# A change to a kernel

A Trainium2 kernel in raw Bass. Each change is traced through the code before it is run; then its result is given, and at the end why.

## The inputs

From the reference program:

~~~python
D_MODEL = 1024
BATCH = 1
SEQ = 256
DEPTH = 1
RET_HEADS = 4
RET_DK = 256
RET_DV = 512
RET_CHUNK = 128
RET_QK_W = RET_HEADS * RET_DK
RET_V_W = RET_HEADS * RET_DV
ATT_GROUPS = ((128, 1), (512, 4), (2048, 16))
N_ATT_GROUPS = len(ATT_GROUPS)
ATT_HEADS_PER_GROUP = 4
ATT_HEAD_DIM = 128
ATT_GROUP_W = ATT_HEADS_PER_GROUP * ATT_HEAD_DIM
N_ATT_HEADS = N_ATT_GROUPS * ATT_HEADS_PER_GROUP
REL_BUCKETS = 32
REL_MAX_DIST = 2048
D_FF = 4 * D_MODEL
N_BRANCHES = 2
RMS_EPS = 1e-6
GN_EPS = 1e-5
ROPE_BASE = 10000.0
IN_SIZES = ([RET_QK_W, RET_QK_W, RET_V_W, RET_V_W]
            + [ATT_GROUP_W] * (3 * N_ATT_GROUPS)
            + [D_MODEL] * N_BRANCHES)
IN_COLS = sum(IN_SIZES)
IN_OFFSETS = [sum(IN_SIZES[:i + 1]) for i in range(len(IN_SIZES) - 1)]
DEPTH_2 = 2
MLA_HEADS = 8
MLA_NOPE = 64
MLA_ROPE = 32
MLA_V = 64
MLA_Q_RANK = 256
MLA_KV_RANK = 128
Q_BLOCK = 128
POS_MAX_OFFSET = 4096
MLSTM_HEADS = 4
MLSTM_DH = 64
MLSTM_CHUNK = 64
M_INIT = -1e30
TOP_K = 2
def setup_inputs(seed=0):
    out = dict(first_inputs(seed))
    for name, value in second_inputs(seed + 1).items():
        if name != "x":
            out[name + "_2"] = value
    return out
def setup_inputs(seed=0):
    import zlib
    import numpy as np
    out = dict(_drawn_inputs(seed))
    spreads = {}
    factors = {'norm1_g': 3.435,
     'ret_gn_g': 5.767,
     'ret_gn_b': 5.675,
     'norm2_g': 2.747,
     'mla_q_norm_2': 8.0,
     'mla_kv_norm_2': 8.0,
     'mlstm_norm_2': 8.0,
     'ssd_conv_b_2': 8.0,
     'ssd_d_2': 8.0,
     'ssd_norm_2': 6.902,
     'router_group_b_2': 8.0,
     'router_expert_b_2': 7.161}
    for name, (base, spread) in spreads.items():
        noise = np.random.default_rng([zlib.crc32(name.encode()), seed]).standard_normal(out[name].shape)
        drawn = base * np.exp(spread * noise) if base else spread * noise
        out[name] = __import__('jax').numpy.asarray(drawn.astype(out[name].dtype))
    for name, factor in factors.items():
        out[name] = (out[name] * factor).astype(out[name].dtype)
    return out
~~~

## The kernel

This version passes the check below. Parts that the changes do not touch are left out, as marked.

~~~python
from contextlib import ExitStack
import concourse.bass as bass
import numpy as np
from concourse import mybir
F32 = mybir.dt.float32
F32R = mybir.dt.float32r
I32 = mybir.dt.int32
ALU = mybir.AluOpType
ACT = mybir.ActivationFunctionType
AX = mybir.AxisListType
P = 128
S = 256
TOK = S // P
D = 1024
KC = D // P
NT = 512
RH, RDK, RDV = 4, 256, 512
GROUPS = ((128, 1), (512, 4), (2048, 16))
AH, ADH = 4, 128
N_AH = len(GROUPS) * AH
BUCKETS, MAX_DIST = 32, 2048
FF_TILES = 4096 // NT
# ... lines 23 to 30 left out
EXPERTS, EGROUPS, EPG = 16, 4, 4
# ... lines 32 to 38 left out
PIECE = 2
UP = 4
N_RET_IN = 12
N_ATT_IN = 9
N_GATE = 4
U_RET_IN = 0
U_ATT_FIRST = U_RET_IN + N_RET_IN * UP
# ... lines 46 to 53 left out
N_ADA = len(ADA_ORDER)
U_MIX = 16 * 6
QUARTERS = 4
QC = KC // QUARTERS
# ... lines 58 to 64 stand in the diff
def hidden_hi(e, q):
    return 4 * (e - 1) + 2 * q + 2
def hidden_read(e, q):
    return 6 * (e - 1) + 3 * q + 1
# ... lines 69 to 73 left out
PRE = 3
# ... lines 75 to 85 left out
ORDER = (1, 0, 2, 3)
# ... lines 87 to 89 left out
E_PIECES = 6 // PIECE
# ... lines 91 to 122 left out
ROUTER = KC * (EGROUPS + EXPERTS)
ROW2 = {}
_at = 0
for _n, _w in (("ln1_g", D), ("ln1_b", D), ("ln2_g", D), ("ln2_b", D), ("q_norm", 256), ("kv_norm", 128),
# ... lines 127 to 131 left out
LN_ROWS = 4 * D
# ... lines 133 to 141 left out
def head_at(p, after):
    q = p - after
    g, h = q // PER_GROUP, q % PER_GROUP // 2
    return g * AH + h if q >= 0 and q % 2 == 0 and g < len(GROUPS) and h < AH else None
def first_unit(j, u):
    return U_RET_IN + PRE * u + j
def ret_tile_end(j):
    return first_unit(j, UP - 1) + 1 if j < PRE else U_RET_IN + (j + 1) * UP
def of_dve(n):
    return sum(k < n for k in DVE_LO)
# ... lines 152 to 155 left out
def program(nc, A):
    ctx = ExitStack()
    with ctx:
# ... lines 159 to 162 left out
        def sem(name):
            return ctx.enter_context(nc.semaphore(name))
# ... lines 165 to 172 left out
        x_sb = sb("x_sb", [P, TOK, D])
        mod = sb("mod", [P, 6 * D])
        ident = sb("ident", [P, P])
        with nc.sbuf_tensor("arena", [P, 20480], F32) as arena:
# ... lines 177 to 179 left out
        sm = sb("sm", [P, 896])
        pos_i = sb("pos_i", [P, TOK], I32)
        og_i = sb("og_i", [P, EGROUPS + 1], I32)
        G = pb("G", [P, 2, NT])
        AC = pb("AC", [P, 4, NT])
        T = pb("T", [P, 2, NT])
        AC_tok = AC[:, :, :].rearrange("p (t c) n -> p t (c n)", t=TOK)
# ... lines 187 to 194 stand in the diff
        ident_loaded = sem("ident_loaded")
        cst_loaded = sem("cst_loaded")
        pos_loaded = sem("pos_loaded")
        lo_ready = sem("lo_ready")
# ... lines 199 to 215 left out
        c_ready = sem("c_ready")
# ... lines 217 to 219 left out
        bias_stored = sem("bias_stored")
# ... lines 221 to 228 left out
        rel_loaded = [sem("rel_loaded%d" % g) for g in range(len(GROUPS))]
# ... lines 230 to 281 left out
        scale_sum = sem("scale_sum")
# ... lines 283 to 339 left out
        sinR = arena[:, 20224:20480].rearrange("p (t n) -> p t n", t=TOK)
        quarter_home = [w_raw[:, a:a + PIECE, :].rearrange("p u n -> p (u n)") for a in (4, 6)]
        quarter_home += [arena[:, a:a + PIECE * UNIT] for a in (12288, 14336, 7680, 9728, 1536, 3584)]
# ... lines 343 to 349 stand in the diff
        tab = sm[0:BUCKETS + 1, 480:480 + N_AH]
        row_banks = [AC[0:AH, 1 + g, :] for g in range(len(GROUPS))]
        bias_vec = arena[0:AH, 6144:7680].rearrange("p (g n) -> p g n", g=len(GROUPS))
        h_sb = arena[:, 3072:5120].rearrange("p (t n) -> p t n", t=TOK)
# ... lines 354 to 360 stand in the diff
            return aqkT[j // 3 % 2][:, 4 * (j % 3):4 * (j % 3) + 4, :].rearrange("p (b x) s -> p b (x s)", b=2)
        rel = [W[:, 0:1536], mod[:, 0:1536], arena[:, 18432:19968]]
        rel = [r.rearrange("p (h n) -> p h n", h=AH) for r in rel]
        a_e = arena[:, 9 * 1024:9 * 1024 + 768].rearrange("p (b n) -> p b n", b=2)
        a_eT = [W[:, 1536:1920], mod[:, 1536:1920]]
# ... lines 366 to 385 left out
        row2 = {n: mod[:, a:b] for n, (a, b) in ROW2.items()}
        V2 = mod[:, ROWS2 + 8:ROWS2 + 8 + 1024].rearrange("p (t n) -> p t n", t=TOK)
# ... lines 388 to 415 left out
        xk_hi, xk_lo = [arena_r[:, a:a + TOK * D].rearrange("p (t n) -> p t n", t=TOK) for a in (10240, 10240 + TOK * D)]
# ... lines 417 to 437 left out
        SP = sm[:, 708:740].rearrange("p (t n) -> p t n", t=TOK)
# ... lines 439 to 460 left out
        def spans(d):
            return ((0, 0, S), (1, P, S)) if d == 0 else ((0, 0, P), (1, 0, S))
        def done(n):
# ... lines 464 to 471 stand in the diff
            def piece(at, s):
                src = A["w_stream"][at] if isinstance(at, int) else A["w_stream"][bass.ds(at, 1), :, :].rearrange("o p n -> p (o n)")
                sp.dma_start(w_raw[:, s * PIECE:(s + 1) * PIECE, :].rearrange("p u n -> p (u n)"), src).then_inc(raw_landed[s], 16)
            def lows_done(n):
                if n <= U_JOINED:
                    sp.wait_ge(lo_ready, n - of_dve(n))
                    if of_dve(n):
                        sp.wait_ge(lo_dve, of_dve(n))
# ... lines 480 to 493 stand in the diff
            def quarter(q):
                for h in range(2):
                    sp.dma_start(quarter_home[2 * q + h], A["w_stream"][2 * q + h]).then_inc(quarter_landed[2 * (q % 2) + h], 16)
# ... lines 497 to 503 stand in the diff
            piece(3 * n_ring, 0)
            sp.wait_ge(ada_used, 2 * KC)
            quarter(3)
            lows_done(2 * PIECE)
            piece(3 * n_ring + 1, 1)
            sp.dma_start(arena[:, 19968:20480], A["const1"][:, 1536:2048]).then_inc(cst_loaded, 16)
            sp.wait_ge(ada_used, KC)
            piece(3 * n_ring - 1, n_ring - 1)
            sp.dma_start(inv_row, A["inv_freq"].partition_broadcast(P)).then_inc(pos_loaded, 16)
            sp.dma_start(pos_i[:, :], A["pos_col"]).then_inc(pos_loaded, 16)
            for r in range(1, U_MIX // (RAW - PIECE)):
                for s in range(2 if r == 1 else 0, n_ring):
                    if s == n_ring - 1:
                        sp.wait_ge(ada_used, ADA_FIRST + PIECE * r)
# ... lines 518 to 520 left out
                if r == 2:
                    sp.dma_start(arena[:, 18432:19968], A["const1"][:, 0:1536]).then_inc(decay_loaded, 16)
            for s in range(n_ring):
                if s == n_ring - 1:
                    sp.wait_ge(ada_used, ADA_FIRST + (N_ADA - 2) * KC)
                else:
                    sp.wait_ge(lo_ready, U_MIX - (RAW - PIECE) + PIECE * (s + 1))
                piece((U_MIX // RAW + N_ADA) * n_ring + s, s)
            with sp.Fori(U_MIX // RAW + 1, U_LAYERS // RAW) as i:
                for s in range(n_ring):
                    sp.wait_ge(lo_ready, i * RAW + PIECE * (s + 1) - RAW)
                    piece(i * n_ring + (N_ADA * n_ring + s), s)
            def expert_piece(at, s):
                src = A["w_expert"][bass.ds(at, 1), :, :].rearrange("o p n -> p (o n)")
                sp.dma_start(w_raw[:, s * PIECE:(s + 1) * PIECE, :].rearrange("p u n -> p (u n)"), src).then_inc(raw_landed[s], 16)
            for l in range(LAYERS):
                n = l * L_UNITS + U_LAYERS
                with sp.Fori(0, L_MOE // RAW) as i:
                    for s in range(n_ring):
                        sp.wait_ge(lo_ready, i * RAW + n + (PIECE * (s + 1) - RAW))
                        piece(i * n_ring + l * (L_MOE // PIECE) + (U_LAYERS // PIECE + N_ADA * n_ring + s), s)
                def row_of(at):
                    return sp.value_load(og_i[0:1, at:at + 1], min_val=0, max_val=(EGROUPS - 1) * EPG * E_PIECES)
                def first_units(at):
                    for u, done_sem in enumerate((unit_landed, raw_landed[0])):
                        src = A["w_expert"][bass.ds(at, 1), :, u * UNIT:(u + 1) * UNIT].rearrange("o p n -> p (o n)")
                        sp.dma_start(w_raw[:, u, :], src).then_inc(done_sem, 16)
                sp.wait_ge(og_ready, 2 * l + 1)
                row = {DOUBLE: row_of(EGROUPS)}
                p = 0
                for v in range(-1, VISITS):
                    for u, j in ([(v + 1, 0), (v + 1, 1)] if v + 1 < VISITS else []) + ([(v, 2)] if v >= 0 else []):
                        if u == 1 and j == 0:
                            sp.wait_ge(og_ready, 2 * l + 2)
                        if ORDER[u % EPG] not in row:
                            row[ORDER[u % EPG]] = row_of(ORDER[u % EPG])
                        sp.wait_ge(lo_ready, n + (L_MOE + PIECE * (p + 1) - RAW))
                        at = row[ORDER[u % EPG]] + (l * (EXPERTS * E_PIECES) + u // EPG * E_PIECES + j)
                        if p == 0:
                            first_units(at)
                        else:
                            expert_piece(at, p % n_ring)
                        p += 1
            for t in range(TOK):
                for b in range(HALVES):
                    cols = slice(b * NT, (b + 1) * NT)
                    sp.wait_ge(x_ready, HALVES * (LAYERS * TOK + t) + b + 1)
                    sp.dma_start(A["out"][0, t * P:(t + 1) * P, cols], x_sb[:, t, cols]).then_inc(out_stored, 16)
            sp.wait_ge(out_stored, 16 * TOK * HALVES)
        @block.gpsimd
        def _(pool):
            pool.memset(mod[:, 2 * D:], 0.0).then_inc(mod_cleared_b, 1)
            def lo(n, k, width):
                raw = raw_slot(n + k) if isinstance(n, int) else k % RAW
                pool.wait_ge(hi_ready, n + (k + 1))
                for a in range(0, UNIT, width):
                    cols = slice(a, a + width)
                    i = pool.tensor_tensor(w_lo[:, k % SLOTS, cols], w_raw[:, raw, cols],
                                           w_hi[:, k % SLOTS, cols].bitcast(F32), ALU.subtract)
# ... lines 580 to 584 left out
            for g in range(len(GROUPS)):
                pool.tensor_copy(onehot_r[:, g, :], onehot[:, g, :]).then_inc(onehot_round, 1)
            for k in range(U_MIX):
                if k not in DVE_LO:
# ... lines 589 to 619 left out
        def _(act):
            def hi(n, k):
# ... lines 622 to 625 left out
                act.wait_ge(raw_landed[raw // PIECE], landed)
# ... lines 627 to 655 left out
            def square(at, t, c):
                act.wait_ge(res_ready, at + HALVES * t + c + 1)
                act.activation(h_sb[:, t, c * NT:(c + 1) * NT], x_sb[:, t, c * NT:(c + 1) * NT], ACT.Square,
# ... lines 659 to 675 left out
            def mod_rows(i):
                act.wait_ge(mod_sum, i - 1)
                v = ADA_ORDER[i]
                act.activation(mod[:, v * D:(v + 1) * D].rearrange("p (b n) -> p b n", b=2), G[:, :, :], ACT.Copy).then_inc(mod_out, 1)
            act.dma_start(onehot, A["onehot"]).then_inc(bias_in_loaded, 16)
            act.dma_start(tab[0:BUCKETS, :], A["rel_bias"]).then_inc(bias_in_loaded, 16)
            act.wait_ge(mod_cleared_b, 1)
            act.dma_start(mod[0:1, 2 * D:], A["b_ada"][:, 2 * D:]).then_inc(ada_b2_loaded, 16)
            act.wait_ge(c_loaded, 16)
            act.activation(csil, ccol, ACT.Silu).then_inc(c_ready, 1)
# ... lines 686 to 693 left out
            def turned_quarter(q):
                act.wait_ge(h_turned, q + 1)
                act.activation(xT_hi[:, QC * q:QC * (q + 1), :], h_full.rearrange("p (c n) -> p c n", n=S), ACT.Copy).then_inc(t_hi, 1)
            his(U_RET_IN, U_RET_IN + 1)
            turned_quarter(0)
            his(U_RET_IN + 1, U_RET_IN + 2)
            for g in range(len(GROUPS)):
                act.wait_ge(bias_row, g + 1)
                act.activation(bias_vec[:, g, :], row_banks[g], ACT.Copy).then_inc(bias_rows_out, 1)
            his(U_RET_IN + 2, U_RET_IN + PRE + 2)
            for q in range(1, QUARTERS):
# ... lines 705 to 713 stand in the diff
                def turned(q, tk):
                    act.wait_ge(rqk_ready, 2 * q + tk + 1)
                    act.activation(qkT[:, 4 * q:4 * (q + 1), tk * P:(tk + 1) * P],
                                   T[:, tk, :].rearrange("p (c n) -> p c n", n=P), ACT.Copy).then_inc(rqk_out, 1)
                last = U_RET_IN + UP * (j + 2)
                his(U_RET_IN + max(UP * (j + 1) + early, PRE * UP - 1), last - 1)
                if len(copies) > TOK:
                    for q, tk in copies[:TOK]:
# ... lines 722 to 727 stand in the diff
                for q, tk in copies[-TOK:]:
                    turned(q, tk)
                if 6 <= j < 6 + RH:
                    h = j - 6
                    act.wait_ge(ro_ready, h + 1)
                    act.activation(tile(h), AC[:, 2:4, :], ACT.Copy).then_inc(ro_out, 1)
                    his(U_RET_IN + UP * (j + 2), U_RET_IN + UP * (j + 2) + 1)
                    root(R_GN + h, sm[:, 32 + 2 * h:34 + 2 * h])
                if 8 <= j < N_RET_IN:
# ... lines 737 to 743 stand in the diff
                    return
                flat = A["rel_scratch"].rearrange("h p n -> h (p n)")[g * AH:(g + 1) * AH, :]
                for t, (c0, n) in enumerate(((0, P), (P, S))):
                    a = S - 1 - t * P
# ... lines 748 to 751 left out
            for p in range(-UP, N_POS):
# ... lines 753 to 764 left out
                if k is not None:
                    g, h = k // AH, k % AH
# ... lines 767 to 769 left out
                    if k == N_AH - 1:
# ... lines 771 to 777 left out
            act.wait_ge(ao_ready, N_AH)
            act.dma_start(norm2_row, A["norm2_g"].partition_broadcast(P)).then_inc(norm2_loaded, 16)
# ... lines 780 to 796 left out
            act.dma_start(arena[:, 17024:17664], A["const2"]).then_inc(cst2_loaded, 16)
            act.dma_start(sel, A["row_select"]).then_inc(cst2_loaded, 16)
            act.dma_start(slot_iota, A["slot_iota"].partition_broadcast(P)).then_inc(cst2_loaded, 16)
            act.wait_ge(h_ready, 2 * HALVES * TOK)
            act.dma_start(row2["ln2_g"], A["norm_f_g"].partition_broadcast(P)).then_inc(normf_loaded, 16)
            act.dma_start(mod[:, LN_ROWS:ROWS2], A["rows2"][0, LN_ROWS:ROWS2].partition_broadcast(P)).then_inc(rows_loaded, 16)
            act.dma_start(cvw, A["conv_col"][0]).then_inc(rows_loaded, 16)
# ... lines 804 to 819 left out
            act.activation(alpha_i[:, :], ident[:, :], ACT.Copy, scale=ALPHA)
# ... lines 821 to 828 left out
            for l in range(LAYERS):
# ... lines 830 to 845 left out
                act.dma_start(mod[:, 0:LN_ROWS], A["rows2"][l, 0:LN_ROWS].partition_broadcast(P))\
# ... lines 847 to 890 left out
                for p in range(N_POS2 + 1):
# ... lines 892 to 928 left out
                    if p == 8:
                        act.wait_ge(unit_used, n + done(L_REST + 2 * UP))
                        act.activation(P2[:, :, 3 * NT:4 * NT], AC[:, 0:2, :], ACT.Copy).then_inc(g_free, 1)
# ... lines 932 to 997 left out
                def gathered(q):
                    act.wait_ge(t_ready, t + (LT_MOE + q + 1))
                    for c in (2 * q, 2 * q + 1):
                        cols = AC[:, q, c % 2 * S:(c % 2 + 1) * S]
# ... lines 1002 to 1004 left out
                def first_hi():
# ... lines 1006 to 1008 left out
                    for w, done_sem in ((slice(0, NT), half_hi), (slice(NT, UNIT), hi_ready)):
# ... lines 1010 to 1021 left out
                act.dma_start(cvw, A["conv_col"][l + 1]).then_inc(rows_loaded, 16)
# ... lines 1023 to 1070 left out
        def _(pe):
# ... lines 1072 to 1119 left out
            def keep_busy(out, count):
                for k in range(count):
                    pe.matmul(out[:, 0:P], ident[:, :], ident[:, :], start=True, stop=True)
            def turn_x(n, t, src, ready, at, busy=(0, 0)):
                for b in range(2):
# ... lines 1125 to 1127 left out
                    pe.wait_ge(ready, at + b + 1)
# ... lines 1129 to 1147 left out
            def down_step(n, k, c, y, t, banks, first, last, y_hi=yT_hi, y_lo=yT_lo):
# ... lines 1149 to 1151 left out
                for j in banks:
                    w = slice(j * NT, (j + 1) * NT)
                    i = mm3(AC[:, 2 * t + j, :], y_hi[:, y, t * P:(t + 1) * P], y_lo[:, y, t * P:(t + 1) * P],
                            w_hi[:, s, w], w_lo[:, s, w], first, last)
                return i
            def down(n, k, nch, first, last, c0=0, y_hi=yT_hi, y_lo=yT_lo):
                for c in range(nch):
                    for t in range(TOK):
                        i = down_step(n, k, c, c0 + c, t, (0, 1), first and c == 0, last and c == nch - 1, y_hi, y_lo)
# ... lines 1161 to 1187 left out
            def turn(n, src, nch):
                for t in range(TOK):
                    if not (isinstance(n, int) and n < TOK):
                        pe.wait_ge(t_lo, n + t - 1)
                    for c in range(nch):
                        i = pe.transpose(T[:, t, c * P:(c + 1) * P], src[:, t, c * P:(c + 1) * P], ident[:, :])
# ... lines 1194 to 1212 left out
            def hidden_up(e):
                for u in range(UP):
# ... lines 1215 to 1222 left out
                    for c in range(KC):
                        w = slice(c * P, (c + 1) * P)
# ... lines 1225 to 1228 left out
            def bias_rows_of(g):
                pe.wait_ge(onehot_round, g + 1)
                for half_tab in (tab_hi, tab_lo):
                    i = pe.matmul(row_banks[g], half_tab[:, g * AH:(g + 1) * AH], onehot_r[:, g, :],
                                  start=half_tab is tab_hi, stop=half_tab is tab_lo)
                i.then_inc(bias_row, 1)
            def mod_sums(i):
# ... lines 1236 to 1239 left out
                for b in range(2):
                    k = pe.matmul(G[:, b, :], ones_col.to_broadcast([P, P]), mod[:, v * D + b * NT:v * D + (b + 1) * NT], start=True, stop=True)
                k.then_inc(mod_sum, 1)
            def quarter_turn(q):
                for i in range(QC):
                    for t in range(TOK):
                        c = QC * q + i
                        o = pe.transpose(turn_bank(q)[:, i * S + t * P:i * S + (t + 1) * P], xs[:, t, c * P:(c + 1) * P], ident[:, :])
                o.then_inc(t_ready, 1)
            def quarter_sums(q):
                pe.wait_ge(ada_summed, q + 1)
                for i in range(2 * QC):
                    o = pe.matmul(sum_cols(q)[:, i:i + 1], mod1[:, q, i * P:(i + 1) * P], ones_col, start=True, stop=True)
# ... lines 1253 to 1262 stand in the diff
                    pe.wait_ge(rope_done, j + 1)
                    if n >= 2:
                        pe.wait_ge(rqk_out, n - 1)
                    for c in range(4):
                        i = pe.transpose(T[:, tk, c * P:(c + 1) * P], tile(j)[:, tk, c * P:(c + 1) * P], ident[:, :])
# ... lines 1268 to 1285 left out
            pre_banks = (G, AC[:, 0:2, :], AC[:, 2:4, :])
            for u in range(QUARTERS):
                pe.wait_ge(t_lo, T_H1 + u + 1)
                for j in range(PRE):
# ... lines 1290 to 1303 stand in the diff
            for j in range(PRE - 1, N_RET_IN):
                if j >= PRE:
                    if j < 10:
                        pe.wait_ge(g_free, G_CREDIT + (j - 1 if j != 4 else 2))
                    else:
                        pe.wait_ge(rg_gated, j - 9)
                    up(0, U_RET_IN + j * UP, (G, AC)[j % 2])
# ... lines 1311 to 1329 left out
            def att_scores(k):
                h, qk = k % AH, aqkT[k // AH % 2]
                pe.wait_ge(g_free, G_CREDIT + M_ATT_IN + 3 * (k // AH) + 2)
                if k >= 1:
                    pe.wait_ge(as_out, k)
                pe.matmul(AC[:, 2, 0:P], qk[:, h, 0:P], qk[:, AH + h, 0:P], start=True, stop=True)
                pe.matmul(AC[:, 2, P:384], qk[:, h, P:S], qk[:, AH + h, :], start=True, stop=True).then_inc(as_ready, 1)
            def att_turn(k):
# ... lines 1338 to 1341 left out
                for c in range(3):
                    i = pe.transpose(T[:, b, c * P:(c + 1) * P], a_e[:, b, c * P:(c + 1) * P], ident[:, :])
                i.then_inc(aeT_ready, 1)
            def att_values(k):
                b, v = k % 2, tile(3 * (k // AH) + 2)[:, :, k % AH * ADH:(k % AH + 1) * ADH]
                pe.wait_ge(g_free, G_CREDIT + M_ATT_IN + 3 * (k // AH) + 3)
# ... lines 1348 to 1370 left out
            pe.wait_ge(ao_out, N_AH)
# ... lines 1372 to 1384 left out
            keep_busy(T[:, 0, :], 15)
# ... lines 1386 to 1403 left out
            for l in range(LAYERS):
# ... lines 1405 to 1627 left out
                def router_biases(c0, c1):
                    raw = raw_slot(n + L_ROUTER)
                    pe.wait_ge(raw_landed[raw // PIECE], (raw_round(n + L_ROUTER) + 1) * 16)
                    for c in range(c0, c1):
                        at = ROUTER + KC + c
# ... lines 1633 to 1748 left out
                for i_t in range(2):
                    for t in range(TOK):
                        pe.transpose(T[:, 1, i_t * S + t * P:i_t * S + (t + 1) * P], hot[:, t, i_t * P:(i_t + 1) * P].bitcast(F32), ident[:, :])
# ... lines 1752 to 1765 left out
                def add_rows(t, c):
                    if l == LAYERS - 1:
                        pe.matmul(AC[:, 2 * t + c, :], alpha_i[:, :], x_sb[:, t, c * NT:(c + 1) * NT], start=False, stop=False)
# ... lines 1769 to 1774 left out
                for j in range(2):
                    for c in range(2):
# ... lines 1777 to 1779 left out
                        w = slice(j * NT, (j + 1) * NT)
# ... lines 1781 to 1794 left out
        def _(dve):
            dep = dve.drain
            def lo(n, dst_hi, dst_lo, c0, nch):
                for t in range(TOK):
                    dve.wait_ge(t_hi, n + t + 1)
                    s = slice(t * P, (t + 1) * P)
# ... lines 1801 to 1805 left out
            def lo_x_half(n, t, b):
                dve.wait_ge(t_hi, n + b + 1)
                chunks, s = slice(4 * b, 4 * b + 4), slice(t * P, (t + 1) * P)
# ... lines 1809 to 1816 left out
            def rstd(n, ap, scale, eps, meanwhile=None):
                dep()
                dve.tensor_scalar(ap, ap, scale, eps, ALU.mult, ALU.add).then_inc(var_ready, 1)
                if meanwhile:
                    meanwhile()
                dve.wait_ge(std_ready, n + 1)
                dve.reciprocal(ap, ap)
                dep()
            def half(c):
                return slice(c * NT, (c + 1) * NT)
# ... lines 1827 to 1833 left out
            def rms_var(at, t):
                dve.wait_ge(sumsq_ready, at + HALVES * (t + 1))
                dve.tensor_tensor(var[t], ssq[:, HALVES * t:HALVES * t + 1], ssq[:, HALVES * t + 1:HALVES * t + 2], ALU.add)
                dep()
                dve.tensor_scalar(var[t], var[t], 1.0 / D, 1e-6, ALU.mult, ALU.add).then_inc(var_ready, 1)
# ... lines 1839 to 1842 left out
            def wide(row, t=TOK):
                return row.unsqueeze(1).to_broadcast([P, t, row.shape[1]])
# ... lines 1845 to 1847 left out
            def norm_scale(sc, A1, g_loaded):
                dve.wait_ge(g_loaded, 16)
                dve.scalar_tensor_tensor(A1, mod[:, sc * D:(sc + 1) * D], 1.0, A1, ALU.add, ALU.mult)
# ... lines 1851 to 1853 left out
            def shifted(t, c, sh, src):
                dve.tensor_tensor(h_sb[:, t, half(c)], src, mod[:, sh * D + c * NT:sh * D + (c + 1) * NT], ALU.add).then_inc(h_ready, 1)
            def dve_lo(i):
# ... lines 1857 to 1869 stand in the diff
                m = mod[:, v * D:(v + 1) * D]
                for s in range(s0, s1):
                    q = (i * KC + s) // PIECE - 2 * (RAW // PIECE)
                    raw = RAW - PIECE + s % PIECE
                    dve.wait_ge(raw_landed[raw // PIECE], 16 * (q + 2))
                    dve.scalar_tensor_tensor(m, w_raw[:, raw, :], csil[:, s:s + 1], m, ALU.mult, ALU.add).then_inc(ada_used, 1)
# ... lines 1876 to 1882 stand in the diff
            for k in range(4):
                dve.memset(wt4[:, k:k + 1], 4.0 - k)
                dve.memset(tie[:, k:k + 1], 3.0 - k)
# ... lines 1886 to 1888 left out
            dep()
            dve.wait_ge(bias_in_loaded, 32)
            dve.tensor_copy(tab_hi, tab)
# ... lines 1892 to 1925 stand in the diff
                dve.wait_ge(unit_used, done(ret_tile_end(j)))
                x = tile(j).rearrange("p t (h x n) -> p t h x n", h=2, x=2)
                raw = (G, AC[:, 0:2, :], AC[:, 2:4, :], AC[:, 0:2, :])[j].rearrange("p t (h x n) -> p t h x n", h=2, x=2)
# ... lines 1929 to 1931 left out
                c, s = [r.unsqueeze(2).to_broadcast([P, TOK, 2, P]) for r in (cosR, sinR)]
# ... lines 1933 to 1940 left out
            def ret_in_tile(j):
                read_tile(tile(j), (G, AC)[j % 2], done(U_RET_IN + (j + 1) * UP))
# ... lines 1943 to 1947 left out
            def group_norm(h):
                o, cols = tile(h), slice(h * RDV, (h + 1) * RDV)
# ... lines 1950 to 1959 left out
                rstd(R_GN + h, sd, 1.0, 1e-5)
# ... lines 1961 to 1964 left out
                dve.tensor_tensor(o, o, wide(mod[:, cols]), ALU.mult)
                dep()
                dve.tensor_tensor(o, o, wide(W[:, cols]), ALU.add)
# ... lines 1968 to 1982 left out
            ret_in_tile(4)
            ret_in_tile(5)
            dve.wait_ge(decay_loaded, 16)
# ... lines 1986 to 1992 stand in the diff
            ret_in_tile(7)
            ada_piece(5)
            group_norm(1)
# ... lines 1996 to 2008 left out
            dve.memset(sm[:, 893:894], 0.0).then_inc(lo_ready, len(DVE_LO))
# ... lines 2010 to 2021 left out
            for p in range(-UP, N_POS):
# ... lines 2023 to 2031 left out
                if k is not None:
                    g, h = k // AH, k % AH
# ... lines 2034 to 2052 left out
            dve.tensor_tensor(adiff.rearrange("p (g n) -> p g n", g=3), amx.rearrange("p (g n) -> p g n", g=3),
                              aM.unsqueeze(1).to_broadcast([P, 3, 8]), ALU.subtract).then_inc(lse_diff, 1)
# ... lines 2055 to 2061 left out
            dve.tensor_tensor(afac.rearrange("p (g n) -> p g n", g=3), afac.rearrange("p (g n) -> p g n", g=3),
                              aD.unsqueeze(1).to_broadcast([P, 3, 8]), ALU.mult)
            dep()
            dve.wait_ge(ao_out, N_AH)
            for g in range(3):
                for h in range(AH):
                    for t in range(TOK):
                        k = (g * AH + h) * 2 + t
# ... lines 2070 to 2169 left out
            def normed(n, t, g, b, out_sem, meanwhile=None, src=x_sb):
# ... lines 2171 to 2223 left out
            for l in range(LAYERS):
# ... lines 2225 to 2270 left out
                rope(qh[:, :, :, NOPE:NOPE + hr], qh[:, :, :, NOPE + hr:QD], t1, t2,
                     *[v.unsqueeze(2).to_broadcast([P, TOK, MH, hr]) for v in (cosM, sinM)]).then_inc(q_ready, 1)
# ... lines 2273 to 2279 left out
                dve.tensor_copy(KF.rearrange("p t (h d) -> p t h d", d=QD)[:, :, :, NOPE:QD],
                                kr.unsqueeze(2).to_broadcast([P, TOK, MH, ROPE])).then_inc(kv_ready, 1)
# ... lines 2282 to 2322 left out
                def mla_out(h):
# ... lines 2324 to 2326 left out
                    dve.tensor_tensor(HB[:, :, h * MV:(h + 1) * MV], AC[:, 3, 0:2 * MV].rearrange("p (t n) -> p t n", t=TOK),
                                      mrden[:, 2 * h:2 * h + 2].unsqueeze(2).to_broadcast([P, TOK, MV]), ALU.mult).then_inc(mo_out, 1)
# ... lines 2329 to 2428 left out
                dve.wait_ge(raw_landed[raw // PIECE], (raw_round(n + L_ROUTER) + 1) * 16)
                dve.tensor_copy(sm[:, 336:336 + 2 * KC], w_raw[:, raw, ROUTER:ROUTER + 2 * KC])
                dve.tensor_tensor(w_raw[:, raw, SCALED:SCALED + ROUTER].rearrange("p (c n) -> p c n", c=KC),
                                  w_raw[:, raw, 0:ROUTER].rearrange("p (c n) -> p c n", c=KC),
                                  w_raw[:, raw, ROUTER:ROUTER + KC].unsqueeze(2).to_broadcast([P, KC, ROUTER // KC]), ALU.mult).then_inc(router_scaled, 1)
# ... lines 2434 to 2546 left out
                for q in range(UP):
# ... lines 2548 to 2550 left out
                    if q == 0:
                        k = L_MOE
                        for w, in_sem, in_n, out_sem in ((slice(0, NT), half_hi, l + 1, half_lo), (slice(NT, UNIT), hi_ready, n + (k + 1), lo_ready)):
# ... lines 2554 to 2557 left out
                    if q == 2:
# ... lines 2559 to 2571 left out
                        dve.tensor_tensor(comb, r_o.unsqueeze(3).to_broadcast([P, TOK, EGROUPS, EPG]),
                                          r_1.unsqueeze(2).to_broadcast([P, TOK, EGROUPS, EPG]), ALU.mult).then_inc(route_in, 1)
# ... lines 2574 to 2578 left out
                def visit_hidden(v):
# ... lines 2580 to 2583 left out
                    at = ORDER[v % EPG] * EPG + v // EPG
# ... lines 2585 to 2661 left out
def weight_stream(a):
    w_in = up_units(a["w_in"][0])
    for j in range(N_ATT_IN):
        if turned_tile(j):
            at = (N_RET_IN + j) * UP
            w_in[at:at + UP] = turned_units(a["w_in"][0][:, (N_RET_IN + j) * NT:(N_RET_IN + j + 1) * NT])
    order = sorted(range(PRE * UP), key=lambda k: first_unit(k // UP, k % UP))
    w_in = np.concatenate([w_in[order], w_in[PRE * UP:]], axis=0)
    parts = [w_in[:U_RET_OUT], down_units(a["w_ret_out"][0]), w_in[U_RET_OUT:], down_units(a["w_att_out"][0]), down_units(a["w_o"][0])]
    ff1 = np.concatenate([up_units(a["w_ff1"][0][:, 0:NT]), turned_units(a["w_ff1"][0][:, NT:])], axis=0).reshape(FF_TILES, UP, P, UNIT)
    ff2 = down_units(a["w_ff2"][0]).reshape(FF_TILES, 4, P, UNIT)
    parts += ffn_units(ff1, ff2)
    for l in range(LAYERS):
        w = a["w_in_2"][l]
        at, sizes = {}, (("cq", 256), ("ckv", 128), ("kr", 32), ("mq", 256), ("mk", 256), ("mv", 256), ("mo", 256),
                         ("mg", 16), ("z", 256), ("xbc", XBC), ("dt", 8))
        c = 0
        for name, n in sizes:
            at[name] = w[:, c:c + n]
            c += n
        first = padded(np.concatenate([at[k] for k in ("cq", "ckv", "kr", "mg", "dt")], axis=1), NT)
        rest = np.concatenate([at[k] for k in ("xbc", "z", "mq", "mk", "mv", "mo")], axis=1)
        tiles = up_units(np.concatenate([first, rest], axis=1))
        parts.append(tiles[:2 * UP])
        parts.append(a["mla_w_ukv_2"][l].reshape(1, P, UNIT))
        parts.append(padded(a["mla_w_uq_2"][l].reshape(2, P, MH * QD), UNIT))
        parts.append(tiles[2 * UP:])
        parts.append(down_units(a["w_out_2"][l]))
        we = a["router_expert_w_2"][l].transpose(1, 0, 2).reshape(D, EXPERTS)
        router = np.concatenate([a["router_group_w_2"][l], we], axis=1)
        affine = np.concatenate([a[k][l].reshape(KC, P).T for k in ("ln1_g_2", "ln1_b_2")], axis=1)
        router = np.concatenate([router.reshape(KC, P, -1).transpose(1, 0, 2).reshape(P, -1), affine], axis=1)
        parts.append(padded(router[None], UNIT))
    units = np.concatenate(parts, axis=0).reshape(-1, RAW, P, UNIT)
    ada = a["w_ada"][0].reshape(KC, P, N_ADA, D).transpose(2, 0, 1, 3)[list(ADA_ORDER)]
    quarters = a["w_ada"][0].reshape(KC, P, N_ADA, QUARTERS, QC * P)[:, :, 0:2].transpose(3, 0, 1, 2, 4)
    quarters = quarters.reshape(QUARTERS, KC // 2, 2, P, QW).transpose(0, 1, 3, 2, 4).reshape(-1, KC, P, UNIT)
    ada = np.concatenate([quarters, ada[2:]], axis=0)
    units, ada = units.reshape(-1, PIECE, P, UNIT), ada.reshape(-1, PIECE, P, D)
    first, n_first = 2 * RAW // PIECE, U_MIX // PIECE
    mixed = np.concatenate([units[:n_first].reshape(-1, RAW // PIECE - 1, PIECE, P, UNIT), ada[first:, None]], axis=1)
    units = np.concatenate([ada[:first], mixed.reshape(-1, PIECE, P, UNIT), units[n_first:]], axis=0)
    return by_piece(units)
def by_piece(units):
    return np.ascontiguousarray(units.reshape(-1, PIECE, P, UNIT).transpose(0, 2, 1, 3)).reshape(-1, P, PIECE * UNIT)
def expert_pieces(a):
    parts = []
    for l in range(LAYERS):
        both = np.concatenate([a["expert_w_gate_2"][l], a["expert_w_up_2"][l]], axis=2)
        for w, down in zip(both, a["expert_w_down_2"][l]):
            parts += [up_units(w), down_units(down)]
    return by_piece(np.concatenate(parts, axis=0))
# ... lines 2714 to 2719 left out
def shape_constants():
# ... lines 2721 to 2725 left out
    decay = np.concatenate([dec, dec[:, :, 0:P]], axis=2).transpose(1, 0, 2).reshape(P, -1).astype(f)
# ... lines 2727 to 2729 left out
    by_p = lambda v: v.reshape(TOK, P, half).transpose(1, 0, 2).reshape(P, -1).astype(f)
    const1 = np.concatenate([decay, by_p(np.cos(ang)), by_p(np.sin(ang))], axis=1)
    onehot = np.zeros((BUCKETS + 1, len(GROUPS), NT), f)
    for g, (win, dil) in enumerate(GROUPS):
        for c in range(NT):
# ... lines 2735 to 2741 left out
    const2 = np.concatenate([tri_f, tri_b, np.ones((P, P), f), mask_f, mask_b], axis=1)
    select = np.zeros((P, 16), f)
    for at in (0, ROW_LO):
        for c in range(4):
            select[at + c, c] = -1.0
            select[at + ROW_B + c, 4 + c] = -1.0
        for c in range(8):
            select[at + 4 + c, 8 + c] = 1.0
    hr = ROPE // 2
    inv_freq = f(10000.0) ** (-np.arange(0, ROPE, 2, dtype=f) / f(ROPE))
    return {"identity": np.eye(P, dtype=f), "const1": const1, "onehot": onehot.reshape(BUCKETS + 1, -1), "const2": const2,
            "row_select": select, "inv_freq": inv_freq.astype(f).reshape(hr)}
def kernel(**inputs):
# ... lines 2755 to 2757 left out
    arrays = shape_constants()
    arrays["w_stream"] = weight_stream(a)
    arrays["w_expert"] = expert_pieces(a)
    arrays["slot_iota"] = np.arange(1, S + 1, dtype=np.float32)
    arrays["c_col"] = a["c"].reshape(KC, P).T
    arrays["x"] = a["x"]
# ... lines 2764 to 2770 stand in the diff
    rows = [np.concatenate([a[n][l].reshape(-1) for n in
                            ("ln1_g_2", "ln1_b_2", "ln2_g_2", "ln2_b_2", "mla_q_norm_2", "mla_kv_norm_2", "mlstm_gate_bias_2",
                             "ssd_dt_bias_2", "ssd_a_log_2", "ssd_d_2", "ssd_norm_2", "mlstm_norm_2", "router_group_b_2",
                             "router_expert_b_2")]) for l in range(LAYERS)]
    arrays["rows2"] = np.stack(rows + rows[-1:])
    conv = [np.concatenate([a["ssd_conv_w_2"][l].T.reshape(XBC_CH, P, CONV).transpose(1, 0, 2).reshape(P, -1),
                            a["ssd_conv_b_2"][l].reshape(XBC_CH, P).T], axis=1) for l in range(LAYERS)]
    arrays["conv_col"] = np.stack(conv + conv[-1:])
    arrays = {n: np.ascontiguousarray(v) for n, v in arrays.items()}
    nc = bacc.Bacc("TRN2", target_bir_lowering=False, num_devices=1)
    A = {n: nc.dram_tensor(n, v.shape, mybir.dt.from_np(v.dtype), kind="ExternalInput").ap() for n, v in arrays.items()}
    A["rel_scratch"] = nc.dram_tensor("rel_scratch", (N_AH, P + 1, NT), F32, kind="Internal").ap()
    A["out"] = nc.dram_tensor("out", a["x"].shape, F32, kind="ExternalOutput").ap()
    program(nc, A)
    r = run_bass_kernel_spmd(nc, [arrays], core_ids=[0])
    return r.results[0]["out"]
~~~

## The check

Each version is built for the chip and then run in the instruction-level simulator with its race detector on. The run must end, and the outputs must be finite and agree with the reference within bounds. A version can fail by a data race, a semaphore race, a deadlock, NaN or inf, wrong values, a read of memory that it has not written, or a refusal by the build. The simulator fills memory that was never written with NaN and refuses most reads of bytes that still belong to an earlier tile.

## Change 1, to the kernel above

~~~diff
--- before.py
+++ after.py
@@ -58,7 +58,8 @@
 QW = 2 * QC * P
 ADA_FIRST = QUARTERS * KC
 N_SUMMED = QUARTERS - 2
-DVE_LO = [U_RET_IN, U_RET_IN + 10] + [U_RET_IN + UP * j - 1 for j in (11, 12, 13)]
+PE_SUM = KC - 1
+DVE_LO = [U_RET_IN + 10, U_RET_IN + 11] + [U_RET_IN + UP * j - 1 for j in (11, 12, 13)]
 U_JOINED = U_ATT_FIRST + UP
 def half_out(e, q):
     return 4 * (e - 1) + 2 * q + 1
@@ -187,8 +188,6 @@
         quarter_landed = [sem("quarter_landed%d" % q) for q in range(2 * 2)]
         raw_landed = [sem("raw_landed%d" % s) for s in range(RAW // PIECE)]
         c_loaded = sem("c_loaded")
-        mod_cleared_a = sem("mod_cleared_a")
-        ada_b_loaded = sem("ada_b_loaded")
         ada_used = sem("ada_used")
         x_loaded = sem("x_loaded")
         rstd_done = sem("rstd_done")
@@ -343,7 +342,8 @@
         mod1 = mod[:, 0:QUARTERS * QW].rearrange("p (q n) -> p q n", q=QUARTERS)
         xs = W.rearrange("p (t n) -> p t n", t=TOK)
         h_full = arena[:, 11776:12288]
-        a_col, s_col, g_col = [sm[:, a:a + KC] for a in (336, 344, 352)]
+        ccol, g_col, a_col = [sm[:, a:a + KC] for a in (336, 344, 208)]
+        b_col = sm[:, 352:352 + 2 * KC]
         onehot = arena[0:BUCKETS + 1, 0:1536].rearrange("p (g n) -> p g n", g=len(GROUPS))
         onehot_r = arena_r[0:BUCKETS + 1, 18432:19968].rearrange("p (g n) -> p g n", g=len(GROUPS))
         tab_hi, tab_lo = [arena_r[0:BUCKETS + 1, a:a + N_AH] for a in (5632, 5632 + N_AH)]
@@ -354,7 +354,7 @@
         ones_col = sm[:, 894:895]
         norm2_row = arena[:, 12288:13312]
         var = [sm[:, 16 + t:17 + t] for t in range(TOK)]
-        ccol, csil = sm[:, 0:8], sm[:, 8:16]
+        csil = sm[:, 8:16]
         ssq = sm[:, 200:204]
         aqkT = [qkT[:, 8 * b:8 * b + 8, :] for b in range(2)]
         def turned_home(j):
@@ -464,8 +464,10 @@
             return n + SLOTS
         def turn_bank(q):
             return T[:, q % 2, :]
+        def sum_bank(q):
+            return T[:, (q + 1) % 2, :]
         def sum_cols(q):
-            return T[:, (q + 1) % 2, 0:2 * QC]
+            return sum_bank(q)[:, 0:2 * QC]
         turned_at = {2: (0,), 3: (1,), 4: (2, 3)}
         @block.sync
         def _(sp):
@@ -480,14 +482,11 @@
                 else:
                     sp.wait_ge(lo_ready, n)
             n_ring = RAW // PIECE
-            sp.dma_start(ccol, A["c_col"]).then_inc(c_loaded, 16)
+            sp.dma_start(sm[:, 336:336 + 4 * KC], A["c_col"]).then_inc(c_loaded, 16)
             sp.dma_start(x_sb[:, :, :], A["x"].rearrange("b (t p) d -> p (b t) d", p=P)).then_inc(x_loaded, 16)
+            sp.dma_start(ident[:, :], A["identity"]).then_inc(ident_loaded, 16)
             piece(0, 2)
-            sp.wait_ge(mod_cleared_a, 1)
-            sp.dma_start(mod[0:1, 0:2 * D], A["b_ada"][:, 0:2 * D]).then_inc(ada_b_loaded, 16)
             piece(1, 3)
-            sp.dma_start(g_col, A["norm1_g"]).then_inc(ident_loaded, 16)
-            sp.dma_start(ident[:, :], A["identity"]).then_inc(ident_loaded, 16)
             def first_units(s):
                 for u in range(PIECE):
                     sp.dma_start(w_raw[:, s * PIECE + u, :], A["w_stream"][2 * n_ring + s][:, u * UNIT:(u + 1) * UNIT]).then_inc(raw_landed[s], 16)
@@ -497,7 +496,7 @@
             first_units(0)
             first_units(1)
             quarter(1)
-            sp.wait_ge(ada_used, KC // 2)
+            sp.wait_ge(ada_used, KC // 2 + 1)
             piece(2 * n_ring + 2, 2)
             quarter(2)
             lows_done(PIECE)
@@ -705,9 +704,7 @@
                 turned_quarter(q)
                 his(U_RET_IN + PRE * q + 2, U_RET_IN + min(PRE * (q + 1) + 2, PRE * UP - 1))
             act.wait_ge(bias_rows_out, len(GROUPS))
-            for g in range(len(GROUPS)):
-                act.dma_start(A["rel_scratch"][g * AH:(g + 1) * AH, 0:P, :],
-                              bias_vec[:, g, :].unsqueeze(1).to_broadcast([AH, P, NT])).then_inc(bias_stored, 16)
+            act.dma_start(A["rel_scratch"][:, P, :].rearrange("(g h) n -> h g n", h=AH), bias_vec).then_inc(bias_stored, 16)
             for j in range(1, N_RET_IN + 1):
                 early = 1 if 7 <= j < 7 + RH else 0
                 copies = [(q, tk) for q in turned_at.get(j, ()) for tk in range(TOK)]
@@ -722,6 +719,8 @@
                         turned(q, tk)
                 his(last - 1, last)
                 if j == 5:
+                    act.wait_ge(bias_stored, 16)
+                    act.dma_start(A["rel_scratch"][:, 0:P, :], A["rel_scratch"][:, P:P + 1, :].to_broadcast([N_AH, P, NT])).then_inc(bias_stored, 16)
                     act.wait_ge(t_lo, T_H1 + QUARTERS)
                     act.dma_start(mod[:, 0:2048], A["gn_g"].partition_broadcast(P)).then_inc(gn_loaded, 16)
                     act.dma_start(W, A["gn_b"].partition_broadcast(P)).then_inc(gn_loaded, 16)
@@ -737,7 +736,7 @@
                     act.wait_ge(unit_used, done(U_RET_IN + UP * (j + 1)))
                     act.activation(tile(j), (G, AC)[j % 2][:, 0:2, :], ACT.Silu).then_inc(rg_gated, 1)
             act.wait_ge(y_ready, RH)
-            act.wait_ge(bias_stored, 16 * len(GROUPS))
+            act.wait_ge(bias_stored, 32)
             def load_bias(q):
                 g = q // 2
                 if q % 2 or g >= len(GROUPS):
@@ -1253,10 +1252,20 @@
                 o.then_inc(scale_sum, 1)
             for g in range(len(GROUPS)):
                 bias_rows_of(g)
-            pe.wait_ge(ident_loaded, 32)
+            pe.wait_ge(ident_loaded, 16)
+            keep_busy(G[:, 0, :], 7)
+            pe.wait_ge(c_ready, 1)
+            pe.wait_ge(raw_landed[3], 16)
+            for i in range(2 * QC):
+                at = (PE_SUM - KC // 2) * QW + i * P
+                o = pe.matmul(G[:, 1, i:i + 1], quarter_home[1][:, at:at + P], csil[:, PE_SUM:PE_SUM + 1], start=True, stop=True)
+                if i == 2 * QC - 2:
+                    o.then_inc(ada_used, 1)
+            o.then_inc(scale_sum, 1)
             pe.wait_ge(h_ready, HALVES * TOK)
             quarter_turn(0)
             quarter_sums(0)
+            keep_busy(G[:, 0, :], 8)
             def ret_turn(j):
                 for tk in range(TOK):
                     n = 2 * j + tk
@@ -1290,14 +1299,14 @@
                     k = first_unit(j, u)
                     if u == 0 and j == 1:
                         pe.wait_ge(bias_rows_out, len(GROUPS))
+                    if j == PRE - 1 and u + 1 < QUARTERS:
+                        quarter_sums(u + 1)
                     low_half(0, k)
                     for t in range(TOK):
                         for q in range(QC):
                             ch, w = QC * u + q, slice(q * NT, (q + 1) * NT)
                             i = mm3(pre_banks[j][:, t, :], xT_hi[:, ch, t * P:(t + 1) * P], xT_lo[:, ch, t * P:(t + 1) * P],
                                     w_hi[:, k % SLOTS, w], w_lo[:, k % SLOTS, w], ch == 0, ch == KC - 1)
-                        if t == 0 and j == PRE - 1 and u + 1 < QUARTERS:
-                            quarter_sums(u + 1)
                     i.then_inc(unit_used, 1)
                     if j == 0 and u + 1 < QUARTERS:
                         quarter_turn(u + 1)
@@ -1857,13 +1866,20 @@
                 k = DVE_LO[i]
                 dve.wait_ge(hi_ready, k + 1)
                 dve.tensor_tensor(w_lo[:, k % SLOTS, :], w_raw[:, raw_slot(k), :], w_hi[:, k % SLOTS, :].bitcast(F32), ALU.subtract).then_inc(lo_dve, 1)
-            def ada_quarter(q, h):
-                dve.wait_ge(quarter_landed[2 * (q % 2) + h] if q else raw_landed[2 + h], 32 if q == 3 else 16)
-                for s in range(KC // 2):
-                    dve.scalar_tensor_tensor(mod1[:, q, :], quarter_home[2 * q + h][:, s * QW:(s + 1) * QW],
-                                             csil[:, h * KC // 2 + s:h * KC // 2 + s + 1], mod1[:, q, :], ALU.mult, ALU.add).then_inc(ada_used, 1)
+            def ada_quarter(q, s0, s1):
+                last = KC - 1 if q else PE_SUM - 1
+                for s in range(s0, s1):
+                    h = s // (KC // 2)
+                    if s % (KC // 2) == 0:
+                        dve.wait_ge(quarter_landed[2 * (q % 2) + h] if q else raw_landed[2 + h], 32 if q == 3 else 16)
+                    w = quarter_home[2 * q + h][:, s % (KC // 2) * QW:(s % (KC // 2) + 1) * QW]
+                    if s == 0:
+                        dve.tensor_scalar(mod1[:, q, :], w, csil[:, 0:1], None, ALU.mult).then_inc(ada_used, 1)
+                    else:
+                        dve.scalar_tensor_tensor(sum_bank(q) if s < last else mod1[:, q, :], w, csil[:, s:s + 1],
+                                                 sum_bank(q) if s > 1 else mod1[:, q, :], ALU.mult, ALU.add).then_inc(ada_used, 1)
                     dep()
-                if h == 1:
+                if s1 == last + 1:
                     dve.memset(sm[:, 892:893], 0.0).then_inc(ada_summed, 1)
             def ada(i, s0, s1):
                 v = ADA_ORDER[i]
@@ -1876,7 +1892,6 @@
                     dep()
                 if s1 == KC:
                     dve.memset(sm[:, 892:893], 0.0).then_inc(ada_summed, 1)
-            dve.memset(mod[:, 0:2 * D], 0.0).then_inc(mod_cleared_a, 1)
             dve.memset(sm[:, 892:893], 0.0).then_inc(unit_used, SLOTS)
             dve.memset(sm[:, 893:894], 0.0).then_inc(g_free, G_CREDIT)
             dve.memset(ones_col, 1.0)
@@ -1892,34 +1907,43 @@
             dep()
             dve.tensor_tensor(tab_lo, tab, tab_hi.bitcast(F32), ALU.subtract).then_inc(tab_split, 1)
             dve.wait_ge(c_ready, 1)
-            dve.wait_ge(ada_b_loaded, 16)
-            ada_quarter(0, 0)
+            b_scale = b_col.rearrange("p (q v c) -> p q v c", v=2, c=QC)[:, :, 1, :]
+            dve.tensor_scalar(b_scale, b_scale, 1.0, None, ALU.add)
             dve.wait_ge(sumsq_ready, 1)
-            rstd(0, sm[:, 16:18], 1.0 / D, 1e-6)
+            rstd(0, sm[:, 16:18], 1.0 / D, 1e-6, lambda: ada_quarter(0, 0, 1))
             dve.memset(sm[:, 892:893], 0.0).then_inc(rstd_done, 1)
-            ada_quarter(0, 1)
-            dve.wait_ge(ident_loaded, 32)
-            def turned_quarter(q):
-                cols = slice(QC * q, QC * (q + 1))
-                dve.wait_ge(scale_sum, q + 1)
-                dve.scalar_tensor_tensor(a_col[:, cols], sum_cols(q)[:, QC:2 * QC], 1.0, g_col[:, cols], ALU.add, ALU.mult)
-                dve.tensor_copy(s_col[:, cols], sum_cols(q)[:, 0:QC])
+            ada_quarter(0, 1, PE_SUM)
+            dve.wait_ge(scale_sum, 1)
+            dve.tensor_tensor(b_col[:, 0:2 * QC], G[:, 1, 0:2 * QC], b_col[:, 0:2 * QC], ALU.add)
+            dep()
+            def turned_quarter(q, meanwhile=None):
+                cols, b = slice(QC * q, QC * (q + 1)), b_col[:, 2 * QC * q:2 * QC * (q + 1)]
+                dve.wait_ge(scale_sum, q + 2)
+                dve.tensor_tensor(b, sum_cols(q), b, ALU.add)
+                dep()
+                dve.tensor_tensor(a_col[:, cols], b[:, QC:2 * QC], g_col[:, cols], ALU.mult)
                 dep()
                 for i in range(QC):
                     c = QC * q + i
                     o = dve.tensor_scalar(h_full[:, i * S:(i + 1) * S], turn_bank(q)[:, i * S:(i + 1) * S],
-                                          a_col[:, c:c + 1], s_col[:, c:c + 1], ALU.mult, ALU.add)
+                                          a_col[:, c:c + 1], b[:, i:i + 1], ALU.mult, ALU.add)
                 o.then_inc(h_turned, 1)
                 dep()
+                if meanwhile:
+                    meanwhile()
                 dve.wait_ge(t_hi, T_H1 + q + 1)
                 dve.tensor_tensor(xT_lo[:, cols, :], h_full.rearrange("p (c n) -> p c n", n=S),
                                   xT_hi[:, cols, :].bitcast(F32), ALU.subtract).then_inc(t_lo, 1)
+            turned_quarter(0)
+            ada_quarter(1, 0, KC)
+            ada_quarter(2, 0, 1)
+            turned_quarter(1, lambda: ada_quarter(2, 1, 2))
+            ada_quarter(2, 2, KC)
+            ada_quarter(3, 0, 1)
+            turned_quarter(2, lambda: ada_quarter(3, 1, 2))
+            ada_quarter(3, 2, KC)
+            turned_quarter(3)
             dve_lo(0)
-            turned_quarter(0)
-            for q in range(1, QUARTERS):
-                for h in range(2):
-                    ada_quarter(q, h)
-                turned_quarter(q)
             dve_lo(1)
             dve.wait_ge(cst_loaded, 16)
             def rotate(j):
@@ -1986,7 +2010,7 @@
             decayed(0)
             decayed(1)
             ada_piece(4)
-            dve.wait_ge(bias_stored, 16 * len(GROUPS))
+            dve.wait_ge(bias_stored, 16)
             ret_in_tile(6)
             group_norm(0)
             decayed(2)
@@ -2764,7 +2788,7 @@
     arrays["rel_bias"] = a["rel_bias"]
     first_b = a["b_ada"][:, 0:2 * D].reshape(-1, 2, QUARTERS, QC * P).transpose(0, 2, 1, 3).reshape(-1, 2 * D)
     arrays["b_ada"] = np.concatenate([first_b, a["b_ada"][:, 2 * D:]], axis=1)
-    arrays["norm1_g"] = a["norm1_g"].reshape(KC, P).T
+    arrays["c_col"] = np.concatenate([a[k].reshape(KC, P).T for k in ("c", "norm1_g")] + [first_b.reshape(-1, P).T], axis=1)
     for name, src in (("norm2_g", "norm2_g"), ("norm_f_g", "norm_f_g"), ("gn_g", "ret_gn_g"), ("gn_b", "ret_gn_b")):
         arrays[name] = a[src].reshape(-1)
     arrays["pos_col"] = a["positions_2"].reshape(TOK, P).T
~~~

### Trace

1. The diff, in order.
 - `PE_SUM = 7`. `DVE_LO` goes from units 0, 10, 43, 47, 51 to 10, 11, 43, 47, 51.
 - `mod_cleared_a` and `ada_b_loaded` are dropped.
 - In `sm`, `ccol` is at 336, `g_col` at 344, `b_col` at 352:368 and `a_col` at 208:216.
 - `sum_bank(q)` is the whole bank T[(q+1)%2].
 - SP loads one [P, 32] column block and loads the identity earlier. One wait becomes `KC // 2 + 1`.
 - ACT stores the bias once to row P of `rel_scratch`, then at j == 5 spreads it DRAM to DRAM. The `bias_stored` totals change to 16 and 32.
 - PE gains `keep_busy`, four matmuls into G[:, 1, 0:4], and an earlier `quarter_sums`.
 - DVE gets a new `ada_quarter`, `turned_quarter` and order. The host rebuilds `c_col`.

2. Host block. `c` and `norm1_g` give 8 columns each. `first_b` is laid out (q, v, 256), so `reshape(-1, P).T` gives 16 columns at 4q + 2v + c. The total is 32 = 4*KC, which fills sm 336:368. `b_scale` selects v = 1 and adds 1. `turned_quarter` takes `b[:, QC:2 * QC]` as scale and `b[:, i:i + 1]` as shift, the same halves as before. The second `c_col` assignment replaces the first. This agrees.

3. Who writes `b_col` and `g_col` before the read? The single DMA raises `c_loaded`, ACT waits 16 for it and raises `c_ready`, and DVE does `dve.wait_ge(c_ready, 1)` first. The removed wait on `ident_loaded` protected `g_col`, which is now covered through `c_ready`. PE waits `ident_loaded` 16, from the only printed increment left. Whether an unprinted line also uses sm 208:216 or 360:368 cannot be seen.

4. Sum of quarter 0. DVE covers s = 0..6 and PE covers s = 7. For i = 0..3, `at` = 1536 + 128i ends at 2048, exactly the width of `quarter_home[1]`. The product w.T @ csil[:, 7] gives the row sums for that chunk. PE waits for `c_ready` and `raw_landed[3]`. The DVE add of G[:, 1, 0:4] waits `scale_sum` 1. Each start=True matmul clears flags only, so the earlier columns keep their data, as the Trainium skill's PSUM page states.

5. Does the in-place sum work without cleared memory? s = 0 writes mod1 by `tensor_scalar`. s = 1 reads mod1 and writes the bank. s = 2..5 (2..6 for q ≥ 1) read and write the bank. The last trip writes mod1, and `dep()` follows each trip. Nothing unwritten is read. `s1 == last + 1` holds at 7 for q = 0 and at 8 otherwise, so `ada_summed` rises four times here.

6. Bank conflicts in T.
 - q = 0: sums in bank 1 while `quarter_turn(0)` writes bank 0.
 - q = 1: sums in bank 0, after DVE itself read it in `turned_quarter(0)`. PE turns quarter 1 into bank 1, after `t_lo` first rose.
 - q = 2: s = 0 goes only to mod1. s = 1 writes bank 1 in `meanwhile`, after the turned data was read and drained. `quarter_turn(2)` targets bank 0.
 - q = 3: the mirror image; bank 0 is free after `turned_quarter(2)` has read it, and `quarter_turn(3)` goes to bank 1.
 `quarter_sums(q)` waits `ada_summed` q + 1 before writing the bank DVE summed in. No two engines meet in a bank.

7. G bank use. `keep_busy` writes G[:, 0], while DVE reads G[:, 1], another bank. The first projection into G waits `t_lo`, later than that DVE read in DVE's own order. This closes.

8. `scale_sum` counts are 1 from the new group, then 2, 3, 4, 5. `turned_quarter(q)` waits q + 2 = 2..5. The earlier `quarter_sums(u + 1)` needs `ada_summed` u + 2. DVE computes it before the matching turned quarter, with no wait on that PE unit. Quarter 3's DMA waits `lows_done(PIECE)`, now plain `lo_ready` 2 from Pool. No cycle.

9. `ada_used` now has two incrementing engines. Quarter 0 gives 7 + 1, the others 8 each: 32 = `ADA_FIRST`. The PE increment sits on i = 2, yet i = 3 still reads slot 3. Could SP overwrite slot 3 early? `piece(3 * n_ring - 1, n_ring - 1)` follows `wait_ge(ada_used, 2 * KC)`. Reaching 16 needs DVE through quarter 1, which comes after `scale_sum` 1 from the i = 3 matmul. This closes.

10. The wait for 5. It can be met by DVE 4 + PE 1 or by DVE 5 alone. `piece(2 * n_ring + 2, 2)` overwrites slot 2, read only by DVE s = 0..3. In both cases four DVE increments have happened, so the bytes are free; that is what the added 1 buys. The increments are nevertheless unordered between the engines, so a detector that objects to any mixed satisfaction of a wait would object here. The memory order holds in either case.

11. `DVE_LO`. `of_dve(2)` and `of_dve(4)` are 0. Pool makes units 0..9 and DVE makes 10 and 11, both in the last prepass group u = 3 (units 9, 10, 11). `dve_lo(0)` needs hi 10, issued by `his(8, 11)` ahead of the last turned quarter. `dve_lo(1)` needs hi 11 from `his(11, 12)` at j = 1. Between the two, ACT does one wait on `bias_rows_out`, its own completions, and one DMA. PE units up to 10 can proceed meanwhile. No cycle in the printed lines.

12. Bias. `bias_vec` [4, 3, 512] matches "(g h) n -> h g n". ACT waits 16 before the spread reads row P, which meets the DMA page's rule that a dependent DMA waits for the first's full increment. Destination rows 0:P are disjoint from the source; only the source repeats. DVE's wait for 16 frees `bias_vec`, read only by the first DMA. The second cannot contribute to that 16, being issued after it. `load_bias` waits 32, both DMAs.

13. Operands. `scalar_tensor_tensor` reads w in SBUF and at most one PSUM tensor, and writes fp32. `b_col` adds one PSUM and one SBUF input. All legal on VectorE.

14. Weighing. Values, banks and counts close. The riskiest new access is the slot-2 reload behind `wait_ge(ada_used, KC // 2 + 1)`, closed for memory by the four certain DVE increments. The residual risk is that wait being reported as a semaphore race because PE and DVE increment without order. A pass is the narrow forecast.

Verdict before the run: it passes the check (chance of passing: 60 in 100).

### Result

The version failed with a semaphore race.

~~~text
SemaphoreRace: SP (I-64) waits for semaphore $109 ada_used >= 5, which can be met by DVE (I-11584) (incremented it to 1), DVE (I-11590) (incremented it to 2), DVE (I-11592) (incremented it to 3), DVE (I-11594) (incremented it to 4), PE (I-4282) (incremented it to 5) and also by DVE (I-11584) (incremented it to 1), DVE (I-11590) (incremented it to 2), DVE (I-11592) (incremented it to 3), DVE (I-11594) (incremented it to 4), DVE (I-11597) (incremented it to 6): on hardware the wait may pass after either.
~~~

## Trying a fix

Step 10 found it: SP I-64's wait for 5 passes on DVE's four plus PE I-4282, or plus DVE I-11597. One engine must count every trip: DVE's add behind `scale_sum` can carry PE's increment, keeping quarter 0 at eight; slot 2 then needs only four.

~~~diff
--- before.py
+++ after.py
@@ -497,5 +497,5 @@
             first_units(1)
             quarter(1)
-            sp.wait_ge(ada_used, KC // 2 + 1)
+            sp.wait_ge(ada_used, KC // 2)
             piece(2 * n_ring + 2, 2)
             quarter(2)
@@ -1260,6 +1260,4 @@
                 at = (PE_SUM - KC // 2) * QW + i * P
                 o = pe.matmul(G[:, 1, i:i + 1], quarter_home[1][:, at:at + P], csil[:, PE_SUM:PE_SUM + 1], start=True, stop=True)
-                if i == 2 * QC - 2:
-                    o.then_inc(ada_used, 1)
             o.then_inc(scale_sum, 1)
             pe.wait_ge(h_ready, HALVES * TOK)
@@ -1915,5 +1913,5 @@
             ada_quarter(0, 1, PE_SUM)
             dve.wait_ge(scale_sum, 1)
-            dve.tensor_tensor(b_col[:, 0:2 * QC], G[:, 1, 0:2 * QC], b_col[:, 0:2 * QC], ALU.add)
+            dve.tensor_tensor(b_col[:, 0:2 * QC], G[:, 1, 0:2 * QC], b_col[:, 0:2 * QC], ALU.add).then_inc(ada_used, 1)
             dep()
             def turned_quarter(q, meanwhile=None):
~~~

Every printed `ada_used` increment now comes from DVE, with a drain between trips, so the wait for 4 has one meaning: s = 0..3 have read slot 2. Quarter 0 still gives 7 + 1, and the total stays 32. Slot 3's reload at 16 follows the add, hence all four PE matmuls through `scale_sum`. No new cycle appears, since those matmuls wait on nothing from `ada_used`. A second fault hidden behind the first, perhaps in left-out lines, is the main risk. Chance of passing: 80 in 100.

The patched version passed the check.

The run confirms that the message is gone and that nothing hidden behind it fails; the patched version was not run on a chip. The patch cures the fault and adds no wait. "One engine must count every trip" is too strong: PE could keep its increment behind `pe.wait_ge(ada_summed, 1)`, ordered after DVE's seven. The return to `KC // 2` was not tested apart.

## Why change 1 failed

An increment that a wait does not count is safe if it is ordered after the wait, or after the increments that the wait counted; here neither held. Before the change DVE alone made these increments, with a drain after each, so the wait had one meaning.

For this wait only the checker objects: slot 2's readers have finished in either case. This follows from the code; not run on a chip.

The trace in hindsight. Step 10 found the lack of order and then set it aside because "the bytes are free". The check lists a semaphore race as a failure apart from a data race, so memory safety did not answer the question.

The printed code was enough. The last waits before PE's increment are for `c_ready` and `raw_landed[3]`, and DVE's fifth does not wait on PE. Step 14 then ranked as residual risk a fault that does not depend on which increment comes first in the run.

Step 8 named only `lows_done(PIECE)` before `quarter(3)`. `sp.wait_ge(ada_used, 2 * KC)` also stands there, and is reachable after DVE's quarter 1 (7 + 1 + 8 = 16), so its "no cycle" holds. Step 11 left out ACT's `turned_quarter(3)`, whose wait on `h_turned` also stands between `his(8, 11)` and `his(11, 12)`. DVE raises that count before `dve_lo(0)`, so this wait closes no cycle either. Step 9's argument about slot 3 stands, and in the patched version it runs through the DVE add.

To carry over. When a change lets a semaphore's increments come from sources that are not ordered with each other, list for each wait the sets of increments that can reach its value. An increment outside such a set that is ordered neither after the wait nor after the increments in the set, and that can meet the wait in place of one of them, is a semaphore race under this check, even if the guarded bytes are free either way.
